# A change to a kernel

A Trainium2 kernel in Tile for eight cores. Each change is traced through the code before it is run; then its result is given, and at the end why.

## The inputs

From the reference program:

~~~python
D_MODEL = 2048
BATCH = 1
SEQ = 512
DEPTH = 1
HEAD_DIM = 128
SB_HEADS = 6
SB_WIDTH = SB_HEADS * HEAD_DIM
SC_GROUPS = 4
SC_WIDTH = SC_GROUPS * HEAD_DIM
GDN_HEADS = 6
GDN_WIDTH = GDN_HEADS * HEAD_DIM
D_MIX = SB_WIDTH + SC_WIDTH + GDN_WIDTH
SC_CONV = 3
GDN_CONV = 4
GDN_CHUNK = 64
SB_BLOCK = 128
D_FF = 4 * D_MODEL
RMS_EPS = 1e-6
L2_EPS = 1e-6
IN_DIM = 3 * SB_WIDTH + 3 * SC_WIDTH + 3 * GDN_WIDTH + GDN_WIDTH + 2 * GDN_HEADS
kernel_name = "hybrid_sb_conv_gdn_block"
_drawn_inputs = setup_float32
def setup_float32(seed: int = 0) -> dict:
    key = jax.random.key(0)
    ks = jax.random.split(key, 14)
    f32 = jnp.float32
    x = jax.random.normal(ks[0], (BATCH, SEQ, D_MODEL), f32)
    norm1_w = 1.0 + 0.02 * jax.random.normal(ks[1], (DEPTH, D_MODEL), f32)
    w_in = jax.random.normal(ks[2], (DEPTH, D_MODEL, IN_DIM), f32) * D_MODEL ** -0.5
    sc_conv_w = jax.random.normal(ks[3], (DEPTH, SC_CONV, SC_WIDTH), f32) * SC_CONV ** -0.5
    gdn_conv_w = jax.random.normal(ks[4], (DEPTH, GDN_CONV, 3 * GDN_WIDTH), f32) * GDN_CONV ** -0.5
    gdn_a_log = jnp.log(jax.random.uniform(ks[5], (DEPTH, GDN_HEADS), f32, 1.0, 16.0))
    dt = jnp.exp(jax.random.uniform(ks[6], (DEPTH, GDN_HEADS), f32, np.log(1e-3), np.log(1e-1)))
    gdn_dt_bias = dt + jnp.log(-jnp.expm1(-dt))
    gdn_norm_w = 1.0 + 0.02 * jax.random.normal(ks[7], (DEPTH, HEAD_DIM), f32)
    w_out = jax.random.normal(ks[8], (DEPTH, D_MIX, D_MODEL), f32) * D_MIX ** -0.5
    norm2_w = 1.0 + 0.02 * jax.random.normal(ks[9], (DEPTH, D_MODEL), f32)
    w_up = jax.random.normal(ks[10], (DEPTH, D_MODEL, D_FF), f32) * D_MODEL ** -0.5
    w_down = jax.random.normal(ks[11], (DEPTH, D_FF, D_MODEL), f32) * D_FF ** -0.5
    final_norm_w = 1.0 + 0.02 * jax.random.normal(ks[12], (D_MODEL,), f32)
    return {"x": x, "norm1_w": norm1_w, "w_in": w_in, "sc_conv_w": sc_conv_w,
            "gdn_conv_w": gdn_conv_w, "gdn_a_log": gdn_a_log, "gdn_dt_bias": gdn_dt_bias,
            "gdn_norm_w": gdn_norm_w, "w_out": w_out, "norm2_w": norm2_w, "w_up": w_up,
            "w_down": w_down, "final_norm_w": final_norm_w}
def setup_float32(seed=0):
    import zlib
    import numpy as np
    out = dict(_drawn_inputs(seed))
    spreads = {}
    factors = {'norm1_w': 2.745,
     'gdn_a_log': 3.216,
     'gdn_norm_w': 30.075,
     'norm2_w': 11.215,
     'final_norm_w': 8.488}
    for name, (base, spread) in spreads.items():
        noise = np.random.default_rng([zlib.crc32(name.encode()), seed]).standard_normal(out[name].shape)
        drawn = base * np.exp(spread * noise) if base else spread * noise
        out[name] = __import__('jax').numpy.asarray(drawn.astype(out[name].dtype))
    for name, factor in factors.items():
        out[name] = (out[name] * factor).astype(out[name].dtype)
    return out
def setup_inputs():
    return {k: jnp.asarray(v).astype(jnp.bfloat16) for k, v in setup_float32(0).items()}
~~~

## The kernel

This version passes the check below. Parts that the changes do not touch are left out, as marked.

~~~python
import contextlib
import numpy as np
import ml_dtypes
from concourse import mybir
import concourse.bass as bass
BF = mybir.dt.bfloat16
F32 = mybir.dt.float32
U16 = mybir.dt.uint16
ALU = mybir.AluOpType
ACT = mybir.ActivationFunctionType
GROUPS = [list(range(8))]
def input_shard_spec():
# ... lines 13 to 18 left out
def _consts():
# ... lines 20 to 22 left out
    mats["ident"] = (r == c)
    mats["triu"] = (r <= c)
    mats["sgt"] = (r > c)
    for s in (1, 2, 4, 8, 16, 32, 64):
        m = ((r // s) % 2 == 0) & (c // s == r // s + 1)
        mats["lv%d" % s] = m | (r == c)
# ... lines 29 to 35 left out
def kernel(tc, ins, outs):
    E = mybir.EngineType
    with (
        tc.sbuf_pool(name="sb", bufs=1) as sb,
        tc.psum_pool(name="ps", bufs=8) as pp,
# ... lines 41 to 45 left out
def _mixer(tc, ins, outs, sb, pp, order):
# ... lines 47 to 56 left out
    def psum(name, dt=F32):
        n = 512 if dt == F32 else 1024
        return pp.tile([128, n], dt, name=name, tag="ps")
    def bcast(dst, srct, **kw):
        with tc.collective(replica_groups=GROUPS, shared_outs=[dst], sems=1) as cc:
            inc = cc.remote_dma_broadcast_einops(dst, srct, remote_sem=cc.sems[0], **kw)
            cc.wait_inc(cc.sems[0], inc, acquire=[dst])
# ... lines 64 to 68 left out
    C = {n: cm[:, k, :] for k, n in enumerate(names)}
    ident = C["ident"]
# ... lines 71 to 73 left out
    for j in range(4):
        if j % 2 == 0:
            xt_ = sb.tile([128, 2, 4, 512], BF, name="x%d" % j, tag="A%d" % (j // 2))
        xp.append(xt_[:, j % 2])
# ... lines 78 to 90 left out
    for t in (1, 0, 2, 4, 3, 5):
        if t in (1, 2, 3):
            wpair = sb.tile([128, 2, 16, 128], BF, name="wp%d" % t, tag="wp%d" % (t - 1))
# ... lines 94 to 96 left out
    def load_w(dst, off, j, n=4):
        nc.sync.dma_start(out=dst[:, n * j:n * j + n, 0:128], in_=w_in[0, 128 * n * j:128 * n * (j + 1), bass.ds(off, 128)].rearrange("(k p) c -> p k c", p=128))
# ... lines 99 to 120 left out
    wout = sb.tile([128, 16, 256], BF, name="wout", tag="wout")
    nc.sync.dma_start(out=wout[:], in_=ins["w_out"][0].rearrange("(k p) c -> p k c", p=128))
# ... lines 123 to 130 left out
    NR = 12 + 6 + 1 + 2
# ... lines 132 to 136 left out
    nc.gpsimd.dma_start(out=abp[:, 0:1], in_=ins["gdn_a_log"][0:1, bass.ds(hh, 1)].to_broadcast((128, 1)))
    nc.gpsimd.dma_start(out=abp[:, 1:2], in_=ins["gdn_dt_bias"][0:1, bass.ds(hh, 1)].to_broadcast((128, 1)))
# ... lines 139 to 142 left out
    def const_tile(shape, v, name, dt=F32, eng=nc.vector):
        t = sb.tile(shape, dt, name=name)
        eng.memset(t[:], v)
# ... lines 146 to 149 left out
    ones = const_tile([128, 128], 1.0, "ones", BF)
# ... lines 151 to 161 left out
    nc.vector.tensor_copy(pm[:], predi[:].to_broadcast((128, 256)))
    ut = {}
    for t in range(3):
        ut[t] = sb.tile([128, 515], BF, name="u%d" % t)
        nc.vector.memset(ut[t][:, 0:3], 0.0)
    warm = psum("warm")
    for _ in range(9):
        nc.tensor.matmul(warm[:], ones[:], wz[:], start=True, stop=True)
    p1p = psum("p1p", BF)
    nc.tensor.transpose(p1p[:, 0:16], prow1[:], ident[0:16, 0:16])
# ... lines 172 to 176 left out
    def stats(j, blocks):
        for tb in blocks:
            jq = sb.tile([128, 512], BF, name="jq", tag="f%d" % tb)
            if tb < 3:
                nc.scalar.activation(jq[:], xp[j][:, tb, :], ACT.Square, accum_out=st[:, tb, j:j + 1])
            else:
                nc.vector.scalar_tensor_tensor(jq[:], xp[j][:, tb, :], 1.0, xp[j][:, tb, :], ALU.mult, ALU.mult, accum_out=st[:, tb, j:j + 1])
    def xpose(j):
        stats(j, (0, 1))
        for g in range(2):
            xtp = psum("xtp", BF)
            for kk in range(2):
                for tb in range(4):
                    nc.tensor.transpose(xtp[:, kk * 512 + tb * 128:kk * 512 + tb * 128 + 128], xp[j][:, tb, (2 * g + kk) * 128:(2 * g + kk + 1) * 128], ident)
            for kk in range(2):
                k = 4 * j + 2 * g + kk
                if k % 4 < 3:
                    nc.vector.tensor_scalar(hT(k), xtp[:, kk * 512:(kk + 1) * 512], pc1[:, k:k + 1], None, ALU.mult)
                else:
                    nc.scalar.activation(hT(k), xtp[:, kk * 512:(kk + 1) * 512], ACT.Copy, scale=pc1[:, k:k + 1])
# ... lines 197 to 200 left out
    def key(j):
        if j == 0:
            kps.append(psum("kps"))
        for k in range(4 * j, 4 * j + 4):
            nc.tensor.matmul(kps[0][:], wt[1][:, k, :], hT(k), start=(k == 0), stop=(k == 15))
    def tok(j):
        if j == 0:
            tps.extend(psum("tps%d" % tb) for tb in range(4))
# ... lines 209 to 220 left out
    pcolp = psum("pcolp", BF)
    nc.tensor.transpose(pcolp[:, 0:NR], prow[:], ident[0:NR, 0:NR])
    rsum = sb.tile([128, 4], F32, name="rsum")
    nc.vector.tensor_reduce(rsum[:], st[:], mybir.AxisListType.X, ALU.add)
    r1 = sb.tile([128, 4], F32, name="r1")
    nc.scalar.activation(r1[:], rsum[:], ACT.Ln, bias=e6[:], scale=1.0 / 2048)
    nc.scalar.activation(r1[:], r1[:], ACT.Exp, scale=-0.5)
    nea = sb.tile([128, 1], F32, name="nea")
    nc.scalar.activation(nea[:], abp[:, 0:1], ACT.Exp)
    dtb = sb.tile([128, 1], F32, name="dtb")
    nc.vector.tensor_copy(dtb[:], abp[:, 1:2])
    nc.vector.tensor_scalar(nea[:], nea[:], -1.0, None, ALU.mult)
    rhl = sb.tile([128, 2, 4], BF, name="rhl")
    nc.vector.tensor_copy(rhl[:, 0, :], r1[:])
    nc.vector.tensor_tensor(rhl[:, 1, :], r1[:], rhl[:, 0, :], ALU.subtract)
    rdg = []
    for u in range(2):
        rd = sb.tile([128, 4, 128], BF, name="rdg%d" % u, tag="h%d" % u)
        nc.vector.tensor_tensor(rd[:], ident.unsqueeze(1).to_broadcast((128, 4, 128)), rhl[:, u, :].unsqueeze(2).to_broadcast((128, 4, 128)), ALU.mult)
        rdg.append(rd)
    pcol = sb.tile([128, NR], F32, name="pcol")
    nc.vector.tensor_copy(pcol[:], pcolp[:, 0:NR])
    tok(2)
    key(3)
    rbp = psum("rbp")
    for u in range(2):
        nc.tensor.matmul(rbp[:], ones[:], rdg[u][:].rearrange("p a b -> p (a b)"), start=(u == 0), stop=(u == 1))
    rbc = sb.tile([128, 512], F32, name="rbc")
    nc.scalar.copy(rbc[:], rbp[:])
# ... lines 250 to 259 stand in the diff
        nc.vector.tensor_scalar(ab[:, :, tb], tps[tb][:, 128:130], r1[:, tb:tb + 1], None, ALU.mult)
    g1 = sb.tile([128, 4], F32, name="g1")
    nc.vector.tensor_scalar(g1[:], ab[:, 0, :], dtb[:, 0:1], 30.0, ALU.add, ALU.min)
    nc.scalar.activation(g1[:], g1[:], ACT.Exp)
    nc.scalar.activation(g1[:], g1[:], ACT.Ln, bias=one[:])
    gg = sb.tile([128, 4], F32, name="gg")
    nc.vector.scalar_tensor_tensor(gg[:], ab[:, 0, :], dtb[:, 0:1], g1[:], ALU.add, ALU.max)
    nc.vector.tensor_scalar(gg[:], gg[:], nea[:, 0:1], None, ALU.mult)
    ghl = sb.tile([128, 2, 4], BF, name="ghl")
    nc.vector.tensor_copy(ghl[:, 0, :], gg[:])
    nc.vector.tensor_tensor(ghl[:, 1, :], gg[:], ghl[:, 0, :], ALU.subtract)
    G = []
    for u in range(2):
        gt = sb.tile([128, 4, 128], BF, name="G%d" % u, tag="h%d" % u)
        nc.vector.tensor_tensor(
            gt[:], C["triu"].unsqueeze(1).to_broadcast((128, 4, 128)),
            ghl[:, u, :].unsqueeze(2).to_broadcast((128, 4, 128)), ALU.mult)
        G.append(gt)
    beta = sb.tile([128, 4], F32, name="beta")
    nc.scalar.activation(beta[:], ab[:, 1, :], ACT.Exp, scale=-1.0)
    sv = sb.tile([128, 4, 128], BF, name="sv")
    for tb in range(4):
        nc.scalar.activation(sv[:, tb, :], tps[tb][:, 0:128], ACT.Copy, scale=r1[:, tb:tb + 1])
    work = []
    def fill(n):
        for _ in range(min(n, len(work))):
            work.pop(0)()
    def queue_proj(t, done, h=None):
        box = []
        sl = slice(0, 512) if h is None else slice(h * 256, (h + 1) * 256)
        n = sl.stop - sl.start
        def mm(k):
            if k == 0:
                box.append(psum("proj%d" % t))
            nc.tensor.matmul(box[0][:, 0:n], wt[t][:, k, :], hT(k)[:, sl], start=(k == 0), stop=(k == 15))
            if k == 15:
# ... lines 296 to 323 stand in the diff
    def evac_z(ps, sl):
        h = sl.start // 256
        nc.vector.tensor_tensor(zraw[:, sl], ps[:, 0:256], rbc[:, sl], ALU.mult)
        e = sb.tile([128, 256], F32, name="ez%d" % h, tag="acc")
# ... lines 328 to 344 stand in the diff
    silu(cp, kT[:], "k")
    nc.vector.tensor_scalar(beta[:], beta[:], 1e30, 1.0, ALU.min, ALU.add)
    nc.vector.reciprocal(beta[:], beta[:])
    fill(9)
    dN = psum("dN")
    for c in range(4):
        for u in range(2):
            nc.tensor.matmul(dN[:, c * 128:(c + 1) * 128], G[u][:, c, :], C["sgt"], start=(u == 0), stop=(u == 1))
    Ds = sb.tile([128, 4, 128], BF, name="Ds", tag="h2")
    nc.scalar.activation(Ds[:].rearrange("p a b -> p (a b)"), dN[:], ACT.Exp)
    nc.vector.tensor_tensor(Ds[:], Ds[:], C["sgt"].unsqueeze(1).to_broadcast((128, 4, 128)), ALU.mult)
    dT = psum("dT")
    for u in range(2):
        nc.tensor.matmul(dT[:], C["sgt"], G[u][:].rearrange("p a b -> p (a b)"), start=(u == 0), stop=(u == 1))
    smp = psum("smp")
    for n, m in enumerate((C["triu"], C["sgt"], ones[:])):
        for u in range(2):
            nc.tensor.matmul(smp[:, 4 * n:4 * n + 4], m, ghl[:, u, :], start=(u == 0), stop=(u == 1))
    eg = sb.tile([128, 12], F32, name="eg")
    nc.scalar.activation(eg[:], smp[:, 0:12], ACT.Exp)
    fill(3)
    ksq = sb.tile([128, 512], BF, name="ksq", tag="ksq")
    nc.scalar.activation(ksq[:], kT[:], ACT.Square)
    kkp = psum("kkp")
    for c in range(4):
        nc.tensor.matmul(kkp[:, c * 128:(c + 1) * 128], kT[:, c * 128:(c + 1) * 128], kT[:, c * 128:(c + 1) * 128], start=True, stop=True)
    ssp = psum("ssp")
    for c in range(4):
        nc.tensor.matmul(ssp[:, c:c + 1], ksq[:, c * 128:(c + 1) * 128], ones[:, 0:1], start=True, stop=True)
    ssk = sb.tile([128, 4], F32, name="ssk")
    nc.vector.tensor_scalar(ssk[:], ssp[:, 0:4], 1e-6, None, ALU.add)
    nrk2 = sb.tile([128, 4], F32, name="nrk2")
    nc.vector.reciprocal(nrk2[:], ssk[:])
    nc.vector.scalar_tensor_tensor(nrk2[:], nrk2[:], -1.0, beta[:], ALU.mult, ALU.mult)
# ... lines 379 to 385 stand in the diff
    bcp = psum("bcp")
    for u in range(2):
        nc.tensor.matmul(bcp[:], ones[:], G[u][:].rearrange("p a b -> p (a b)"), start=(u == 0), stop=(u == 1))
    ebc = sb.tile([128, 512], BF, name="ebc")
    nc.scalar.activation(ebc[:], bcp[:], ACT.Exp)
    ktp = psum("ktp", BF)
    for c in range(4):
        nc.tensor.transpose(ktp[:, c * 128:(c + 1) * 128], kT[:, c * 128:(c + 1) * 128], ident)
    kbs = sb.tile([128, 4], F32, name="kbs")
    nkb = sb.tile([128, 4, 128], BF, name="nkb")
# ... lines 396 to 497 stand in the diff
        h, kbs_ = BANKS[bi]
        z = psum("z%d" % bi)
        zt.append(z)
        n = 0
        for i, kb in enumerate(kbs_):
            q0 = max(kb * 128, h * 256)
            w = (h + 1) * 256 - q0
            nc.tensor.matmul(z[:, n:n + w], sk_[:, kb * 128:(kb + 1) * 128], sq_[:, q0:q0 + w], start=(i == 0), stop=False, skip_group_check=True)
            if kb * 128 == q0:
                nc.tensor.matmul(z[:, n:n + 128], ident, C["mneg"], start=False, stop=False, skip_group_check=True)
            n += w
        t30 = sb.tile([128, 512], F32, name="t30_%d" % bi, tag=("e0", "e1", "acc")[bi])
        nc.vector.tensor_scalar(t30[:, 0:n], z[:, 0:n], 30.0, None, ALU.min)
        nc.scalar.activation(t30[:, 0:n], t30[:, 0:n], ACT.Exp)
        nc.scalar.activation(t30[:, 0:n], t30[:, 0:n], ACT.Ln, bias=one[:])
        sp_ = sb.tile([128, 512], BF, name="spt%d" % bi, tag="f%d" % bi)
        nc.vector.tensor_tensor(sp_[:, 0:n], z[:, 0:n], t30[:, 0:n], ALU.max)
        spt.append(sp_)
    def region(h, kb):
        bi = 0 if h == 0 else 1 + kb // 2
        q0 = max(kb * 128, h * 256)
        off = 0 if kb % 2 == 0 else 256
        return bi, off, q0, (h + 1) * 256 - q0
    def sb_sums(h):
        nk = 2 * h + 2
        for kb in range(nk):
            bi, off, q0, w = region(h, kb)
            for jb in range(kb, nk):
                bj, offj, qj, wj = region(h, jb)
                d = off + qj - q0
                nc.tensor.matmul(zt[bi][:, d:d + wj], C["ntri"] if jb == kb else nones[:], spt[bj][:, offj:offj + wj], start=False, stop=(jb == nk - 1), skip_group_check=True)
        for bi, (hb, kbs_) in enumerate(BANKS):
            if hb == h:
                n = 512 if kbs_ == (0, 1) and h == 1 else 384
                w_ = sb.tile([128, 512], BF, name="wT%d" % bi, tag="h%d" % bi)
                nc.scalar.activation(w_[:, 0:n], zt[bi][:, 0:n], ACT.Exp)
                wT.append(w_)
    ysend = [sb.tile([128, 2, 256], BF, name="ysend%d" % h) for h in range(2)]
    def sb_out(h):
        hsl = slice(h * 256, (h + 1) * 256)
        yp = psum("yp%d" % h)
        nk = 2 * h + 2
        for kb in range(nk):
            bi, off, q0, w = region(h, kb)
# ... lines 542 to 547 stand in the diff
        S = st_["S"]
        vnp = psum("vnp")
        st_["vnp"] = vnp
        nc.tensor.matmul(vnp[:, 0:128], TT[pr][:, cc_, :], vb[:, c, :], start=True, stop=(c == 0))
        if c > 0:
            nc.tensor.matmul(vnp[:, 0:128], nWT[:, c, :], S[:], start=False, stop=True)
        vn = sb.tile([128, 128], BF, name="vn%d" % c, tag="vn", bufs=2)
        nc.vector.tensor_copy(vn[:], vnp[:, 0:128])
        st_["vn"] = vn
    def scan_b(c):
        pr, cc_ = c // 2, c % 2
        S, vn, vnp = st_["S"], st_["vn"], st_["vnp"]
        if c < 3:
            nc.tensor.matmul(vnp[:, 128:256], kdc[:, c, :], vn[:], start=True, stop=True)
            Sn = sb.tile([128, 128], BF, name="S%d" % c, tag="S", bufs=2)
            if c == 0:
                nc.vector.tensor_copy(Sn[:], vnp[:, 128:256])
            else:
                nc.vector.scalar_tensor_tensor(Sn[:], S[:], eg[:, 8 + c:9 + c], vnp[:, 128:256], ALU.mult, ALU.add)
        if cc_ == 0:
            st_["op"] = psum("op")
        osl = st_["op"][:, cc_ * 128:(cc_ + 1) * 128]
        nc.tensor.matmul(osl, vn[:], AT[:, c, :], start=True, stop=(c == 0))
        if c > 0:
            nc.tensor.matmul(osl, S[:], qd[:, c * 128:(c + 1) * 128], start=False, stop=True)
        if c < 3:
            st_["S"] = Sn
    ozs = {}
    def norm_a(pr):
        hsl = slice(pr * 256, (pr + 1) * 256)
        op = st_["op"]
        osq = sb.tile([128, 256], BF, name="osq%d" % pr)
        nc.scalar.activation(osq[:], op[:, 0:256], ACT.Square)
        oz = sb.tile([128, 256], F32, name="oz%d" % pr, tag="oz%d" % pr)
        nc.vector.tensor_tensor(oz[:], op[:, 0:256], zg[:, hsl], ALU.mult)
        ozs[pr] = oz, osq
    def norm_b(pr):
        hsl = slice(pr * 256, (pr + 1) * 256)
        oz, osq = ozs[pr]
        mp = psum("mp")
        nc.tensor.matmul(mp[:, 0:256], c13[:], qsq[:, hsl], start=True, stop=False)
        nc.tensor.matmul(mp[:, 0:256], meanm[:], osq[:], start=False, stop=True)
        rr = sb.tile([128, 256], F32, name="rr%d" % pr, tag="rr%d" % pr)
        nc.scalar.activation(rr[:], mp[:, 0:256], ACT.Ln, bias=e10[:])
        nc.scalar.activation(rr[:], rr[:], ACT.Exp, scale=-0.5)
        nc.vector.tensor_tensor(oz[:], oz[:], sgz[pr][:], ALU.mult)
        nc.vector.tensor_tensor(ysend[pr][:, 0, :], oz[:], rr[:], ALU.mult)
        nc.vector.copy_predicated(ysend[pr][:, 0, :], pm[:], ysc[1][:, hsl])
    yT = []
    def send_y(h):
# ... lines 598 to 612 stand in the diff
        if part != 1:
            ops[h, m] = psum("op%d%d" % (h, m))
        ps = ops[h, m]
        for r in range(8) if part is None else range(4 * part, 4 * part + 4):
            for jj in range(2):
                kb = r if jj == 1 else (10 + r if r < 6 else r + 2)
                nc.tensor.matmul(ps[:, 0:256], wout[:, kb, msl], yT[h][:, r, jj, :], start=(r == 0 and jj == 0), stop=False)
        if part == 0:
            return
        for b in range(2):
            nc.tensor.matmul(ps[:, b * 128:(b + 1) * 128], xo[:, 2 * h + b, msl], ident, start=False, stop=(b == 1))
        if m == 0:
            xs1 = sb.tile([128, 2, 256], BF, name="xs1_%d" % h)
            xr = sb.tile([128, 2, 256], BF, name="xr1_%d" % h, tag=("f0", "f1")[h])
            ops[h] = xs1, xr
# ... lines 628 to 665 stand in the diff
        x1o = sb.tile([128, 4, 256], BF, name="x1o", tag="e0")
        def send_x(h):
            xf = sb.tile([128, 8, 2, 256], BF, name="x1T%d" % h, tag="A%d" % (2 + h))
            bcast(xf[:], ops[h][0][:], repeat="R p j t -> S p R j t")
            x1T.append(xf)
        def x_own(h):
            xtp1 = psum("xtp1", BF)
            for b in range(2):
                for m in range(2):
                    nc.tensor.transpose(xtp1[:, b * 256 + m * 128:b * 256 + (m + 1) * 128], ops[h][1][:, m, b * 128:(b + 1) * 128], ident)
            nc.vector.tensor_copy(x1o[:, 2 * h:2 * h + 2, :].rearrange("p a b -> p (a b)"), xtp1[:, 0:512])
        send_x(0)
        send_y(1)
        x_own(0)
        x1f = sb.tile([128, 4, 256], BF, name="x1f", tag="e1")
        fwp = psum("fwp")
        nc.tensor.matmul(fwp[:, 0:256], C["sel8"][0:8, :], fw8[:], start=True, stop=True)
        fw = sb.tile([128, 256], F32, name="fw")
        nc.scalar.copy(fw[:], fwp[:, 0:256])
        blk8f = sb.tile([128, 128], F32, name="blk8f")
        nc.vector.tensor_copy(blk8f[:], C["blk8"])
        act = [sb.tile([128, 8, 256], BF, name="act%d" % h) for h in range(2)]
        r2 = sb.tile([128, 4], F32, name="r2")
        s2 = sb.tile([128, 4], F32, name="s2")
        for h in range(2):
            for f in range(8):
# ... lines 692 to 697 stand in the diff
                    bcast(x1f[:], x1o[:], rearrange="R (S a) t e -> S (a R) t e")
                ps = psum("up")
                for k in range(16):
                    nc.tensor.matmul(ps[:, 0:256], wup[:, k, f * 128:(f + 1) * 128], x1T[h][:, k // 2, k % 2, :], start=(k == 0), stop=(k == 15))
                rl = sb.tile([128, 256], F32, name="rl", tag=("oz0", "oz1", "rr0")[f % 3])
                nc.scalar.activation(rl[:], ps[:, 0:256], ACT.Relu)
                nc.vector.tensor_tensor(act[h][:, f, :], rl[:], rl[:], ALU.mult)
                if h == 1 and f == 2:
                    for b in range(4):
                        jk = sb.tile([128, 256], BF, name="jk", tag="jk", bufs=2)
                        nc.scalar.activation(jk[:], x1f[:, b, :], ACT.Square, accum_out=s2[:, b:b + 1])
                if h == 1 and f == 4:
                    s2p = psum("s2p")
                    nc.tensor.matmul(s2p[:, 0:4], blk8f[:], s2[:], start=True, stop=True)
                    nc.vector.tensor_scalar(r2[:], s2p[:, 0:4], 1.0 / 2048, 1e-6, ALU.mult, ALU.add)
                    nc.vector.reciprocal(r2[:], r2[:])
        rcvs = {}
# ... lines 715 to 721 stand in the diff
                for f in range(8):
                    wv = wdn[f // 2][:, f % 2, :]
                    if last:
                        mv = wv.rearrange("p (c u e) -> p c u e", c=8, u=2)[:, (n % 2) * 4:(n % 2) * 4 + 4, n // 2, :]
                    else:
                        mv = wv[:, n * 512:(n + 1) * 512]
                    nc.tensor.matmul(ps[:], act[b // 2][:, f, (b % 2) * 128:(b % 2) * 128 + 128], mv, start=(f == 0), stop=(f == 7))
                    if f == 2 and b > 0 and n == 2:
                        fin_a(b - 1)
                    if f == 2 and b > 0 and n == 3:
                        fin_b(b - 1)
                        send_out(b - 1)
                dst = part[:, n // 2, (n % 2) * 4:(n % 2) * 4 + 4, :].rearrange("p c e -> p (c e)") if last else part[:, n * 512:(n + 1) * 512]
                if n % 2 == 0:
                    nc.vector.tensor_copy(dst, ps[:])
                else:
                    nc.scalar.copy(dst, ps[:])
                if last and n % 2 == 1:
                    bcast(rcv[:, n // 2], part[:, n // 2], rearrange="R (S a) c e -> S (a c) R e")
            if not last:
                bcast(rcv[:], part[:], rearrange="R (S a) (c e) -> S (a c) R e", sizes={"e": 256})
        fins = {}
        def fin_a(b):
            last = b == 3
            rcv = rcvs[b]
            x2 = sb.tile([128, 256], F32, name="x2", tag="x2", bufs=2)
            fp = psum("fp")
            for u in range(2):
                usl = slice(u * 128, (u + 1) * 128)
                if u == 0 or last:
                    for r in range(8):
                        nc.tensor.matmul(fp[:, usl], ident, rcv[:, u, r, :] if last else rcv[:, r, usl], start=(r == 0), stop=(r == 7))
                    src = fp[:, usl]
                else:
                    fs = sb.tile([128, 128], F32, name="fs", tag="rr1")
                    nc.vector.tensor_reduce(fs[:], rcv[:, :, usl].rearrange("p r e -> p e r"), mybir.AxisListType.X, ALU.add)
                    src = fs[:]
                nc.vector.scalar_tensor_tensor(x2[:, usl], src, r2[:, b:b + 1], x1f[:, b, usl], ALU.mult, ALU.add)
            ss = sb.tile([128, 1], F32, name="ss", tag="ss", bufs=2)
            jk2 = sb.tile([128, 256], BF, name="jk2", tag="jk", bufs=2)
            nc.scalar.activation(jk2[:], x2[:], ACT.Square, accum_out=ss[:])
            fins[b] = x2, ss
        def fin_b(b):
            x2, ss = fins[b]
            fsp = psum("fsp")
            nc.tensor.matmul(fsp[:, 0:1], blk8f[:], ss[:], start=True, stop=True)
            rf = sb.tile([128, 1], F32, name="rf", tag="rf", bufs=2)
            nc.scalar.activation(rf[:], fsp[:, 0:1], ACT.Ln, bias=e6[:], scale=1.0 / 2048)
            nc.scalar.activation(rf[:], rf[:], ACT.Exp, scale=-0.5)
            of = sb.tile([128, 256], BF, name="of", tag="of", bufs=2)
            nc.vector.scalar_tensor_tensor(of[:], x2[:], rf[:, 0:1], fw[:], ALU.mult, ALU.mult)
            fins[b] = of
        def send_out(b):
            of = fins[b]
            oall = sb.tile([128, 8, 256], BF, name="oall%d" % b, tag=("oal", "wtok")[b % 2])
            bcast(oall[:], of[:], repeat="R p e -> S p R e")
# ... lines 778 to 786 left out
~~~

## The check

Each version is built for the chip and then run in the instruction-level simulator with its race detector on. The run must end, and the outputs must be finite and agree with the reference within bounds. A version can fail by a data race, a semaphore race, a deadlock, NaN or inf, wrong values, a read of memory that it has not written, or a refusal by the build. The simulator fills memory that was never written with NaN and refuses most reads of bytes that still belong to an earlier tile. Tile gives a tile its slot at its first write; tiles of one tag take their slots in the order in which the code first writes them, while other ready work may be reordered; a deadlock over slots is found when the kernel is built.

## Change 1, to the kernel above

~~~diff
--- before.py
+++ after.py
@@ -250,10 +250,10 @@
     tok(3)
     order.close()
     order.enter_context(tc.manual_schedule(engines={E.PE, E.Pool, E.SP}))
-    diag = sb.tile([128, 12, 128], BF, name="diag")
-    for k in (4, 5, 6, 7, 0, 1, 2, 3, 8, 9, 10, 11):
+    diag = sb.tile([128, 8, 128], BF, name="diag")
+    for k in (4, 5, 6, 7, 8, 9, 10, 11):
         eng = nc.vector if 4 <= k < 8 else nc.gpsimd
-        eng.tensor_scalar(diag[:, k, :], ident, pcol[:, k:k + 1], None, ALU.mult)
+        eng.tensor_scalar(diag[:, k - 4, :], ident, pcol[:, k:k + 1], None, ALU.mult)
     nc.vector.tensor_tensor(ut[1][:, 3:515], kps[0][:], rbc[:], ALU.mult)
     ab = sb.tile([128, 2, 4], F32, name="ab")
     for tb in range(4):
@@ -296,28 +296,28 @@
                 done(box[0], sl)
         for k in range(16):
             work.append(lambda k=k: mm(k))
-    def conv(t):
+    def conv(t, c0=0, n=512):
         ps = psum("conv%d" % t)
         for i in range(4):
-            nc.tensor.matmul(ps[:], diag[:, 4 * t + i, :], ut[t][:, i:i + 512], start=(i == 0), stop=(i == 3))
+            nc.tensor.matmul(ps[:, 0:n], diag[:, 4 * t + i - 4, :], ut[t][:, c0 + i:c0 + i + n], start=(i == 0), stop=(i == 3))
         return ps
     def sigmoid(src, name, n=512):
-        e = sb.tile([128, n], F32, name=name, tag="acc")
+        e = sb.tile([128, n], F32, name=name, tag="acc", bufs=1)
         nc.scalar.activation(e[:], src, ACT.Exp, scale=-1.0)
         nc.vector.tensor_scalar(e[:], e[:], 1e30, None, ALU.min)
         nc.scalar.activation(e[:], e[:], ACT.Ln, bias=one[:])
         nc.scalar.activation(e[:], e[:], ACT.Exp, scale=-1.0)
         return e
-    def silu(cp, dst, name):
-        e = sigmoid(cp[:], "e" + name)
-        nc.vector.tensor_tensor(dst, cp[:], e[:], ALU.mult)
+    def silu(cp, dst, name, n=512):
+        e = sigmoid(cp[:, 0:n], "e" + name, n)
+        nc.vector.tensor_tensor(dst, cp[:, 0:n], e[:], ALU.mult)
     def evac_u(t):
-        return lambda ps, sl: nc.vector.tensor_tensor(ut[t][:, 3:515], ps[:], rbc[:], ALU.mult)
+        return lambda ps, sl: nc.vector.tensor_tensor(ut[t][:, 3 + sl.start:3 + sl.stop], ps[:, 0:sl.stop - sl.start], rbc[:, sl], ALU.mult)
     sq_ = sb.tile([128, 512], BF, name="sbq")
     sk_ = sb.tile([128, 512], BF, name="sbk")
     zraw = sb.tile([128, 512], BF, name="zraw")
     def evac_sq(ps, sl):
-        nc.vector.scalar_tensor_tensor(sq_[:], ps[:], 128.0 ** -0.5, rbc[:], ALU.mult, ALU.mult)
+        nc.vector.scalar_tensor_tensor(sq_[:, sl], ps[:, 0:256], 128.0 ** -0.5, rbc[:, sl], ALU.mult, ALU.mult)
     def evac_sk(ps, sl):
         nc.vector.tensor_tensor(sk_[:, sl], ps[:, 0:256], rbc[:, sl], ALU.mult)
     sgz = [None, None]
@@ -328,17 +328,17 @@
         nc.vector.tensor_scalar(e[:], zraw[:, sl], -80.0, None, ALU.max)
         nc.scalar.activation(e[:], e[:], ACT.Exp, scale=-1.0)
         nc.scalar.activation(e[:], e[:], ACT.Ln, bias=one[:])
-        sgz[h] = sb.tile([128, 256], F32, name="sgz%d" % h, tag=("ch", "ksq")[h])
+        sgz[h] = sb.tile([128, 256], F32, name="sgz%d" % h, tag=("e1", "ksq")[h])
         nc.scalar.activation(sgz[h][:], e[:], ACT.Exp, scale=-1.0)
         nc.vector.tensor_scalar(zg[:, sl], zraw[:, sl], pcol[:, 18:19], None, ALU.mult)
-        nc.vector.tensor_tensor(ysc[0][:, sl], accs[0][:, sl], sk_[:, sl], ALU.mult)
-        nc.vector.tensor_tensor(ysc[1][:, sl], accs[1][:, sl], zraw[:, sl], ALU.mult)
     ysc = [sb.tile([128, 512], BF, name="ysc%d" % j) for j in range(2)]
     accs = [None, None]
     zg = sb.tile([128, 512], BF, name="zg")
     queue_proj(0, evac_u(0))
-    queue_proj(2, evac_u(2))
-    queue_proj(4, evac_sq)
+    queue_proj(2, evac_u(2), 0)
+    queue_proj(4, evac_sq, 0)
+    queue_proj(5, evac_sk, 0)
+    queue_proj(3, evac_z, 0)
     fill(4)
     cp = conv(1)
     kT = sb.tile([128, 512], BF, name="kT")
@@ -379,7 +379,7 @@
     nM = sb.tile([128, 4, 128], BF, name="nM", tag="h3")
     for c in range(4):
         nc.vector.scalar_tensor_tensor(nM[:, c, :], kkp[:, c * 128:(c + 1) * 128], nrk2[:, c:c + 1], Ds[:, c, :], ALU.mult, ALU.mult)
-    fill(3)
+    fill(6)
     DTi = sb.tile([128, 4, 128], BF, name="DTi")
     nc.scalar.activation(DTi[:].rearrange("p a b -> p (a b)"), dT[:], ACT.Exp)
     nc.gpsimd.tensor_tensor(DTi[:], DTi[:], C["triu"].unsqueeze(1).to_broadcast((128, 4, 128)), ALU.mult)
@@ -396,102 +396,14 @@
     kdc = sb.tile([128, 4, 128], BF, name="kdc")
     ktv = ktp[:, 0:512].rearrange("p (c d) -> p c d", c=4)
     fill(4)
-    TT = [None, None]
-    Tn = [None, None]
-    qT = sb.tile([128, 512], BF, name="qT")
-    qsq = sb.tile([128, 512], BF, name="qsq")
-    qd = sb.tile([128, 512], BF, name="qd")
-    AT = sb.tile([128, 4, 128], BF, name="AT")
-    vT = sb.tile([128, 512], BF, name="vT", tag="ksq")
-    vb = sb.tile([128, 4, 128], BF, name="vb")
-    rk = sb.tile([128, 4], F32, name="rk")
-    for s in (1, 2, 4, 8, 16, 32, 64):
-        Rs = []
-        for pr in range(2):
-            rp = psum("rp")
-            for c in range(2):
-                sl = slice(c * 128, (c + 1) * 128)
-                rhs = ident if s == 1 else TT[pr][:, c, :]
-                nc.tensor.matmul(rp[:, sl], ident, ident, start=True, stop=False)
-                nc.tensor.matmul(rp[:, sl], nM[:, 2 * pr + c, :], rhs, start=False, stop=True)
-            R = sb.tile([128, 2, 128], BF, name="R_%d_%d" % (s, pr), tag="R%d" % pr, bufs=2)
-            nc.vector.tensor_tensor(
-                R[:], rp[:, 0:256].rearrange("p (c d) -> p c d", c=2),
-                C["lv%d" % s].unsqueeze(1).to_broadcast((128, 2, 128)), ALU.mult)
-            Rs.append(R)
-            fill(1)
-        if s == 1:
-            nc.vector.tensor_tensor(kbs[:], nrk2[:], eg[:, 0:4], ALU.mult)
-            nc.vector.tensor_tensor(nkb[:], ktv, kbs[:].unsqueeze(2).to_broadcast((128, 4, 128)), ALU.mult)
-        if s == 2:
-            nc.vector.tensor_tensor(kdc[:], ktv, eg[:, 4:8].unsqueeze(2).to_broadcast((128, 4, 128)), ALU.mult)
-        for pr in range(2):
-            R = Rs[pr]
-            tp = psum("tp")
-            for c in range(2):
-                if s > 1:
-                    nc.tensor.matmul(tp[:, c * 128:(c + 1) * 128], Tn[pr][:, c, :], R[:, c, :], start=True, stop=True)
-            if s < 64:
-                for c in range(2):
-                    rhs = ident if s == 1 else Tn[pr][:, c, :]
-                    nc.tensor.matmul(tp[:, 256 + c * 128:256 + (c + 1) * 128], R[:, c, :], rhs, start=True, stop=True)
-            if s == 1:
-                TT[pr] = R
-            else:
-                nt = sb.tile([128, 2, 128], BF, name="TT_%d_%d" % (s, pr), tag="TT%d" % pr, bufs=2)
-                nc.scalar.copy(nt[:].rearrange("p a b -> p (a b)"), tp[:, 0:256])
-                TT[pr] = nt
-            if s < 64:
-                nt2 = sb.tile([128, 2, 128], BF, name="T_%d_%d" % (s, pr), tag="T%d" % pr, bufs=2)
-                cpy = nc.scalar.copy if pr == 0 else nc.vector.tensor_copy
-                cpy(nt2[:].rearrange("p a b -> p (a b)"), tp[:, 256:512])
-                Tn[pr] = nt2
-            fill(1)
-        if s == 1:
-            cq = conv(0)
-            silu(cq, qT[:], "q")
-        if s == 4:
-            nc.scalar.activation(qsq[:], qT[:], ACT.Square, scale=1.024)
-            nc.gpsimd.tensor_tensor(qd[:], qT[:], ebc[:], ALU.mult)
-            qkp = psum("qkp")
-            for c in range(4):
-                nc.tensor.matmul(qkp[:, c * 128:(c + 1) * 128], kT[:, c * 128:(c + 1) * 128], qT[:, c * 128:(c + 1) * 128], start=True, stop=True)
-            nc.vector.tensor_tensor(AT[:].rearrange("p a b -> p (a b)"), qkp[:], DTi[:].rearrange("p a b -> p (a b)"), ALU.mult)
-            nc.scalar.activation(rk[:], ssk[:], ACT.Ln)
-            nc.scalar.activation(rk[:], rk[:], ACT.Exp, scale=-0.5)
-            nc.vector.tensor_tensor(rk[:], rk[:], beta[:], ALU.mult)
-        if s == 8:
-            cv = conv(2)
-            silu(cv, vT[:], "v")
-        if s == 32:
-            vtp = psum("vtp", BF)
-            for c in range(4):
-                nc.tensor.transpose(vtp[:, c * 128:(c + 1) * 128], vT[:, c * 128:(c + 1) * 128], ident)
-            nc.vector.tensor_tensor(vb[:], vtp[:, 0:512].rearrange("p (c d) -> p c d", c=4), rk[:].unsqueeze(2).to_broadcast((128, 4, 128)), ALU.mult)
-    fill(len(work))
-    nWT = sb.tile([128, 4, 128], BF, name="nWT")
-    for pr in range(2):
-        wp = psum("wp")
-        for c in range(2):
-            nc.tensor.matmul(wp[:, c * 128:(c + 1) * 128], nkb[:, 2 * pr + c, :], TT[pr][:, c, :], start=True, stop=True)
-        nc.scalar.copy(nWT[:, 2 * pr:2 * pr + 2, :].rearrange("p a b -> p (a b)"), wp[:, 0:256])
-    def sc_acc(j, a0, a1):
-        ch = sb.tile([128, 514], BF, name="ch%d" % j, tag="ch")
-        nc.gpsimd.memset(ch[:, 0:2], 0.0)
-        nc.gpsimd.tensor_tensor(ch[:, 2:514], a0, a1, ALU.mult)
-        acc = sb.tile([128, 512], F32, name="acc%d" % j)
-        tmp = sb.tile([128, 512], F32, name="tmp%d" % j, tag="tmp")
-        scl = 128.0 ** 0.5 if j == 1 else 1.0
-        nc.gpsimd.tensor_scalar(acc[:], ch[:, 0:512], pcol[:, 12 + 3 * j:13 + 3 * j], scl, ALU.mult, ALU.mult)
-        for i in (1, 2):
-            nc.gpsimd.tensor_scalar(tmp[:], ch[:, i:i + 512], pcol[:, 12 + 3 * j + i:13 + 3 * j + i], scl, ALU.mult, ALU.mult)
-            nc.gpsimd.tensor_tensor(acc[:], acc[:], tmp[:], ALU.add)
-        return acc
-    accs[0] = sc_acc(0, ut[0][:, 3:515], ut[1][:, 3:515])
-    accs[1] = sc_acc(1, sq_[:], ut[2][:, 3:515])
-    for h in range(2):
-        queue_proj(5, evac_sk, h)
-        queue_proj(3, evac_z, h)
+    def pool_fma(dst, src, w, n):
+        tmp = sb.tile([128, n], F32, name="tmp", tag="tmp")
+        nc.gpsimd.tensor_scalar(tmp[:], src, w, None, ALU.mult)
+        nc.gpsimd.tensor_tensor(dst, dst, tmp[:], ALU.add)
+    cq = sb.tile([128, 512], F32, name="cq", tag="e0")
+    nc.gpsimd.tensor_scalar(cq[:], ut[0][:, 0:512], pcol[:, 0:1], None, ALU.mult)
+    for i in (1, 2, 3):
+        pool_fma(cq[:], ut[0][:, i:i + 512], pcol[:, i:i + 1], 512)
     BANKS = [(0, (0, 1)), (1, (0, 1)), (1, (2, 3))]
     zt, spt, wT = [], [], []
     def sb_z(bi):
@@ -542,6 +454,113 @@
             nc.tensor.matmul(yp[:, 256 - w:256], sv[:, kb, :], wT[bi][:, off:off + w], start=(kb == 0), stop=(kb == nk - 1))
         nc.scalar.copy(ysend[h][:, 1, :], yp[:, 0:256])
         nc.vector.copy_predicated(ysend[h][:, 1, :], pm[:], ysc[0][:, hsl])
+    TT = [None, None]
+    Tn = [None, None]
+    qT = sb.tile([128, 512], BF, name="qT")
+    qsq = sb.tile([128, 512], BF, name="qsq")
+    qd = sb.tile([128, 512], BF, name="qd")
+    AT = sb.tile([128, 4, 128], BF, name="AT")
+    vT = sb.tile([128, 512], BF, name="vT", tag="ksq")
+    vb = sb.tile([128, 4, 128], BF, name="vb")
+    rk = sb.tile([128, 4], F32, name="rk")
+    def v_out(h):
+        vtp = psum("vtp", BF)
+        for c in range(2):
+            nc.tensor.transpose(vtp[:, c * 128:(c + 1) * 128], vT[:, h * 256 + c * 128:h * 256 + (c + 1) * 128], ident)
+        nc.vector.tensor_tensor(vb[:, 2 * h:2 * h + 2, :], vtp[:, 0:256].rearrange("p (c d) -> p c d", c=2), rk[:, 2 * h:2 * h + 2].unsqueeze(2).to_broadcast((128, 2, 128)), ALU.mult)
+    for s in (1, 2, 4, 8, 16, 32, 64):
+        Rs = []
+        for pr in range(2):
+            rp = psum("rp")
+            for c in range(2):
+                sl = slice(c * 128, (c + 1) * 128)
+                rhs = ident if s == 1 else TT[pr][:, c, :]
+                nc.tensor.matmul(rp[:, sl], ident, ident, start=True, stop=False)
+                nc.tensor.matmul(rp[:, sl], nM[:, 2 * pr + c, :], rhs, start=False, stop=True)
+            R = sb.tile([128, 2, 128], BF, name="R_%d_%d" % (s, pr), tag="R%d" % pr, bufs=2)
+            nc.vector.tensor_tensor(
+                R[:], rp[:, 0:256].rearrange("p (c d) -> p c d", c=2),
+                C["lv%d" % s].unsqueeze(1).to_broadcast((128, 2, 128)), ALU.mult)
+            Rs.append(R)
+            fill(2)
+        if s == 1:
+            nc.vector.tensor_tensor(kbs[:], nrk2[:], eg[:, 0:4], ALU.mult)
+            nc.vector.tensor_tensor(nkb[:], ktv, kbs[:].unsqueeze(2).to_broadcast((128, 4, 128)), ALU.mult)
+        if s == 2:
+            nc.vector.tensor_tensor(kdc[:], ktv, eg[:, 4:8].unsqueeze(2).to_broadcast((128, 4, 128)), ALU.mult)
+        for pr in range(2):
+            R = Rs[pr]
+            tp = psum("tp")
+            for c in range(2):
+                if s > 1:
+                    nc.tensor.matmul(tp[:, c * 128:(c + 1) * 128], Tn[pr][:, c, :], R[:, c, :], start=True, stop=True)
+            if s < 64:
+                for c in range(2):
+                    rhs = ident if s == 1 else Tn[pr][:, c, :]
+                    nc.tensor.matmul(tp[:, 256 + c * 128:256 + (c + 1) * 128], R[:, c, :], rhs, start=True, stop=True)
+            if s == 1:
+                TT[pr] = R
+            else:
+                nt = sb.tile([128, 2, 128], BF, name="TT_%d_%d" % (s, pr), tag="TT%d" % pr, bufs=2)
+                nc.scalar.copy(nt[:].rearrange("p a b -> p (a b)"), tp[:, 0:256])
+                TT[pr] = nt
+            if s < 64:
+                nt2 = sb.tile([128, 2, 128], BF, name="T_%d_%d" % (s, pr), tag="T%d" % pr, bufs=2)
+                cpy = nc.scalar.copy if pr == 0 else nc.vector.tensor_copy
+                cpy(nt2[:].rearrange("p a b -> p (a b)"), tp[:, 256:512])
+                Tn[pr] = nt2
+            fill(2)
+        if s == 2:
+            silu(conv(2, 0, 256), vT[:, 0:256], "v0", 256)
+        if s == 4:
+            silu(cq, qT[:], "q")
+            nc.scalar.activation(rk[:], ssk[:], ACT.Ln)
+            nc.scalar.activation(rk[:], rk[:], ACT.Exp, scale=-0.5)
+            nc.vector.tensor_tensor(rk[:], rk[:], beta[:], ALU.mult)
+        if s == 8:
+            v_out(0)
+        if s == 32:
+            sb_z(0)
+        if s == 16:
+            nc.scalar.activation(qsq[:], qT[:], ACT.Square, scale=1.024)
+            nc.gpsimd.tensor_tensor(qd[:], qT[:], ebc[:], ALU.mult)
+            qkp = psum("qkp")
+            for c in range(4):
+                nc.tensor.matmul(qkp[:, c * 128:(c + 1) * 128], kT[:, c * 128:(c + 1) * 128], qT[:, c * 128:(c + 1) * 128], start=True, stop=True)
+            nc.vector.tensor_tensor(AT[:].rearrange("p a b -> p (a b)"), qkp[:], DTi[:].rearrange("p a b -> p (a b)"), ALU.mult)
+    fill(len(work))
+    nWT = sb.tile([128, 4, 128], BF, name="nWT")
+    for pr in range(2):
+        wp = psum("wp")
+        for c in range(2):
+            nc.tensor.matmul(wp[:, c * 128:(c + 1) * 128], nkb[:, 2 * pr + c, :], TT[pr][:, c, :], start=True, stop=True)
+        nc.scalar.copy(nWT[:, 2 * pr:2 * pr + 2, :].rearrange("p a b -> p (a b)"), wp[:, 0:256])
+    chs = [sb.tile([128, 514], BF, name="ch%d" % j) for j in range(2)]
+    scw = sb.tile([128, 6], F32, name="scw")
+    nc.gpsimd.tensor_scalar(scw[:, 0:3], pcol[:, 12:15], 1.0, None, ALU.mult)
+    nc.gpsimd.tensor_scalar(scw[:, 3:6], pcol[:, 15:18], 128.0 ** 0.5, None, ALU.mult)
+    for j in range(2):
+        accs[j] = sb.tile([128, 512], F32, name="sacc%d" % j)
+        nc.gpsimd.memset(chs[j][:, 0:2], 0.0)
+    def sc_acc(j, h):
+        a0, a1 = (ut[0], ut[1]) if j == 0 else (sq_, ut[2])
+        sl = slice(h * 256, h * 256 + 256)
+        us = slice(h * 256 + 3, h * 256 + 259)
+        nc.gpsimd.tensor_tensor(chs[j][:, 2 + h * 256:258 + h * 256], a0[:, us] if j == 0 else a0[:, sl], a1[:, us], ALU.mult)
+        nc.gpsimd.tensor_scalar(accs[j][:, sl], chs[j][:, sl], scw[:, 3 * j:3 * j + 1], None, ALU.mult)
+        for i in (1, 2):
+            pool_fma(accs[j][:, sl], chs[j][:, h * 256 + i:h * 256 + i + 256], scw[:, 3 * j + i:3 * j + i + 1], 256)
+    def sc_out(h):
+        sl = slice(h * 256, h * 256 + 256)
+        nc.vector.tensor_tensor(ysc[0][:, sl], accs[0][:, sl], sk_[:, sl], ALU.mult)
+        nc.vector.tensor_tensor(ysc[1][:, sl], accs[1][:, sl], zraw[:, sl], ALU.mult)
+    sc_acc(0, 0)
+    sc_acc(1, 0)
+    sc_acc(0, 1)
+    queue_proj(2, evac_u(2), 1)
+    queue_proj(4, evac_sq, 1)
+    queue_proj(5, evac_sk, 1)
+    queue_proj(3, evac_z, 1)
     st_ = {"S": None}
     def scan_a(c):
         pr, cc_ = c // 2, c % 2
@@ -598,15 +617,13 @@
         yf = sb.tile([128, 8, 2, 256], BF, name="yT%d" % h, tag="yT%d" % h)
         bcast(yf[:], ysend[h][:], repeat="R p j t -> S p R j t")
         yT.append(yf)
-    def dummy(n):
-        d = psum("dummy")
-        for _ in range(n):
-            nc.tensor.matmul(d[:], ones[:], sq_[:], start=True, stop=True)
     wdn = []
-    for q in range(4):
-        wd = sb.tile([128, 2, 2048], BF, name="wdn%d" % q, tag=("A0", "A1", "wp0", "wp1")[q])
+    def load_wdn(q):
+        wd = sb.tile([128, 2, 2048], BF, name="wdn%d" % q, tag=("A0", "A1", "wp0", "wout")[q])
         nc.sync.dma_start(out=wd[:], in_=ins["w_down"][0, 256 * q:256 * q + 256, :].rearrange("(k p) c -> p k c", p=128))
         wdn.append(wd)
+    for q in range(3):
+        load_wdn(q)
     ops = {}
     def out_proj(h, m, part=None):
         msl = slice(m * 128, (m + 1) * 128)
@@ -628,38 +645,40 @@
         xs1, xr = ops[h]
         nc.scalar.activation(xs1[:, m, :], ps[:, 0:256], ACT.Copy, scale=pcol[:, 19 + m:20 + m])
         nc.vector.tensor_copy(xr[:, m, :], ps[:, 0:256])
-    fill(4)
     scan_a(0)
+    fill(5)
+    scan_b(0)
+    sb_sums(0)
     fill(6)
-    scan_b(0)
-    fill(6)
-    sb_z(0)
     scan_a(1)
     fill(5)
+    sc_out(0)
+    sb_out(0)
     scan_b(1)
-    fill(6)
-    scan_a(2)
-    fill(5)
     norm_a(0)
-    sb_sums(0)
-    scan_b(2)
     fill(6)
     norm_b(0)
-    sb_out(0)
+    send_y(0)
+    silu(conv(2, 256, 256), vT[:, 256:512], "v1", 256)
     fill(10)
-    send_y(0)
+    sc_acc(1, 1)
+    fill(16)
+    v_out(1)
     sb_z(1)
     sb_z(2)
+    scan_a(2)
+    fill(8)
+    scan_b(2)
+    fill(4)
     scan_a(3)
-    fill(12)
+    fill(len(work))
     scan_b(3)
-    fill(4)
-    dummy(6)
     out_proj(0, 0)
     out_proj(0, 1)
     norm_a(1)
     sb_sums(1)
     norm_b(1)
+    sc_out(1)
     sb_out(1)
     def rest():
         x1T = []
@@ -692,6 +711,7 @@
                 if h == 0 and f == 2:
                     out_proj(1, 0)
                     out_proj(1, 1)
+                    load_wdn(3)
                     send_x(1)
                 if h == 0 and f == 3:
                     x_own(1)
@@ -715,7 +735,7 @@
         def down(b):
             last = b == 3
             part = sb.tile([128, 2, 8, 128] if last else [128, 2048], BF, name="part%d" % b, tag=("wp2", "yT0")[b % 2])
-            rcv = sb.tile([128, 2, 8, 128] if last else [128, 8, 256], BF, name="rcv%d" % b, tag=("yT1", "wout")[b % 2])
+            rcv = sb.tile([128, 2, 8, 128] if last else [128, 8, 256], BF, name="rcv%d" % b, tag=("yT1", "wp1")[b % 2])
             rcvs[b] = rcv
             for n in range(4):
                 ps = psum("dn")
~~~

### Trace

1. The hunks in order.
 - `diag` shrinks from 12 to 8 slices, indexed `k - 4`.
 - `conv`, `sigmoid`, `silu`, `evac_u` and `evac_sq` take column ranges; tag "acc" gets `bufs=1`.
 - `evac_z` loses its two `ysc` writes, and `sgz[0]` moves from tag "ch" to "e1".
 - Projections 2, 4, 5 and 3 are queued as half 0 first. `fill(3)` becomes `fill(6)`.
 - The q convolution moves to Pool (`cq`, tag "e0"). The inversion loop moves below the sb functions, with `fill(2)`, `v_out` and `sb_z(0)` inside.
 - `sc_acc` is split by half, and `sc_out` is new. The half 1 projections are queued after the loop.
 - `dummy` goes. `wdn[3]` moves to tag "wout" and is loaded late.
 - The scan sequence is rewritten, with `sc_out(0)` and `sc_out(1)` placed in it.
 - `rcv1` and `rcv3` move to tag "wp1".

2. `diag`: k runs over 4..11 and writes slices 0..7. `conv(1)` reads `4 * t + i - 4` = 0..3 and `conv(2)` reads 4..7. `conv(0)` has no caller left. The indices close.

3. Is each half projection emitted before its readers? The first queue holds 16 items each for 0, 2h0, 4h0, 5h0 and 3h0, 80 in all. Fills before `cq` are 4 + 9 + 3 + 6 + 4 = 26.
 - Projection 0 ends at item 16, so `cq`'s reads of `ut[0][:, i:i + 512]` follow its evacuation.
 - Each trip of the s loop adds 8: 34, 42, 50, 58, 66, 74, then the rest.
 - `conv(2, 0, 256)` sits at the end of s = 2, at 42, and needs 32. It reads columns 0..258 of `ut[2]`: 0..2 come from the memset and 3..258 from `evac_u` half 0.
 - `sb_z(0)` at s = 32, at 74, needs `sq_` (48) and `sk_` (64).
 - `evac_z` half 0 falls in s = 64.
 All counts suffice.

4. The second queue holds 2h1, 4h1, 5h1 and 3h1, 64 items.
 - Fills 5, 6, 5 and 6 reach 22 before `conv(2, 256, 256)`, which needs 16.
 - `fill(10)` reaches 32, exactly what `sc_acc(1, 1)` needs for `sq_[:, 256:512]`.
 - `fill(16)` reaches 48, exactly what `sb_z(2)` needs for `sk_[:, 256:512]`.
 - `fill(8)` and `fill(4)` reach 60, and `fill(len(work))` finishes 64, which emits `evac_z` half 1 before `norm_b(1)` reads `sgz[1]`.

5. Do the moved tags form a slot cycle?
 - "e0": `cq` is last read by `silu(cq, qT[:], "q")` at s = 4; `t30_0` follows at s = 32.
 - "e1": `sgz[0]` is last read in `norm_b(0)`, which stands before `sb_z(1)`, the writer of `t30_1`.
 - "ksq": `vT` is last read in `v_out(1)`, before `sgz[1]` is written at item 64.
 - "acc": `ev1`, `t30_2` and `ez1` come in that order, each used up where it is made.
 - "wout": `load_wdn(3)` stands after `out_proj(1, 1)`, the last reader of `wout`.
 - "wp1": its weights are t = 2 and t = 4, both used up by item 32 of the second queue, long before `down(1)`.
 No later tile is needed to free an earlier one.

6. `sc_acc` columns: half 0 writes `chs` 2..257 and reads up to 257, with 0..1 from the memset. Half 1 writes 258..513 and reads 256..513; 256 and 257 come from half 0. `accs[j]` halves are both written before use. The Pool operands are all SBUF, as the Trainium skill's PSUM page requires, since GpSimd has no PSUM access: `ut`, `sq_`, `pcol` and `scw` are SBUF tiles.

7. `v_out(0)` at s = 8 reads `rk`, made at s = 4, and `vT[:, 0:256]`, made at s = 2. `v_out(1)` precedes `scan_a(2)`, which reads `vb[:, 2, :]`. `AT` and `qd` are made at s = 16, before any scan.

8. With the `ysc` writes gone from `evac_z`, who writes `ysc` before each reader? The only writers left are in `sc_out(h)`: `ysc[0][:, sl]` and `ysc[1][:, sl]`. The readers are `nc.vector.copy_predicated(ysend[pr][:, 0, :], pm[:], ysc[1][:, hsl])` in `norm_b` and the same form with `ysc[0]` in `sb_out`.
 - Half 0: `sc_out(0)` stands before `sb_out(0)`, `norm_a(0)` and `norm_b(0)`. `sk_` and `zraw` half 0 and both `accs` half 0 are made earlier. This half closes.
 - Half 1: the printed order is `norm_a(1)`, `sb_sums(1)`, `norm_b(1)`, `sc_out(1)`, `sb_out(1)`. So `norm_b(1)` reads `ysc[1][:, 256:512]` while its only writer is emitted one call later.

9. Could something else have filled those bytes, or could scheduling repair the order? `ysc[1]` is written by `sc_out(0)` in columns 0..255 only; no memset or DMA among the printed lines names it. Tile derives dependencies from code order, so the later write becomes write-after-read behind the copy. Both are on Vector, and the reader goes first on every legal schedule. The source columns therefore hold no value written by this kernel. Before the change, `evac_z` half 1 wrote them inside the fills ahead of `norm_b(1)`.

10. The consequence: the copy's source operand is 256 columns of never-written SBUF, NaN in the simulator. Where `pm` selects it, that NaN would go into `ysend[1]` and on through `send_y(1)` to every core. `sb_out(1)` itself is sound, since `sc_out(1)` precedes it.

11. Weighing: counts, tags and indices hold elsewhere, and no certain build fault shows. The read of `ysc[1][:, 256:512]` in `norm_b(1)` before `sc_out(1)` is certain on every schedule. NaN further on is its consequence, so the first failure should be the read of unwritten memory.

Verdict before the run: it reads memory that it has not written, or goes out of bounds (chance of passing: 4 in 100).

### Result

The version read memory that it had not written, or went out of bounds.

~~~text
concourse.bass_interp.WorkerFailure: Worker process crashed during simulation: 1 (exit code 1), 2 (exit code 1), 3 (exit code 1), 4 (exit code 1), 5 (exit code 1), 6 (exit code 1), 7 (exit code 1), 8 (exit code 1)
Worker 1 raised RuntimeError: Attempt to read data for sbuf tensor ysc1_489 (id: 77) accessed memory that's uninitialized
(The other workers' errors are in this exception's `raised`, and on stderr.)
~~~

## Trying a fix

Steps 8 and 9 found this fault: the tensor `ysc1_489` in the message is `ysc[1]`, whose half 1 `norm_b(1)` reads before `sc_out(1)` writes it. A repair must put that write before both readers; half 0 already has this order.

~~~diff
--- before.py
+++ after.py
@@ -678,6 +678,6 @@
     norm_a(1)
     sb_sums(1)
+    sc_out(1)
     norm_b(1)
-    sc_out(1)
     sb_out(1)
     def rest():
~~~

Everything `sc_out(1)` reads is emitted by then: both `accs` halves by `sc_acc(0, 1)` and `sc_acc(1, 1)`, `sk_` and `zraw` by `fill(len(work))`. The swap adds no tile and changes no count or tag. The remaining risk is a fault that the early stop hid, in the later `wdn3`, `rcv1` or `rcv3` slots or in the numbers; the recounted tags make that the smaller weight. Chance of passing: 85 in 100.

The patched version passed the check.

The words "both readers" above are too wide for `ysc[1]`: in half 1 only `norm_b(1)` reads it, and `sb_out(1)` reads `ysc[0]`, which was written in time before the patch as well. The run confirms that the read is gone and that the outputs agree within bounds; the patched version was not run on a chip. The patch cures the fault and keeps every part of the change. It gives up one freedom: `sc_out(1)`, its `ysc[0]` multiply included, now stands ahead of `norm_b(1)` in code order. Right after `fill(len(work))` would serve as well, since all its inputs are emitted by then.

## Why change 1 failed

Tile takes dependencies from code order, so a write that stands after a read becomes a write after the read, never its source. Before the change `evac_z` wrote both `ysc` halves, and the fills emptied the queue ahead of the reader. A chip would be harmed too (not run): on cores where `pm` selects, stale bytes would go into `ysend[1]` and through the exchange.

The trace in hindsight. Steps 8 and 9 decided it, and both hold: they listed the writers left for `ysc`, compared the two calls, and showed that Tile cannot reorder them.

Recounted: 80 first-queue items; 26 popped before `cq`; 34, 42, 50, 58, 66, 74 after the loop trips up to s = 32; then 22, 32, 48, 56, 60 and 64 in the second queue.

The pairing of weights in "wp1" in step 5 leans on left-out lines. The pass of the patched version settles the slot, column and space doubts for the build and simulator only. Step 10's spread of NaN was never reached, because the read itself was refused.

To carry over. When a change moves a write to another place in the code, list every reader of each tile it writes, part by part, and check that for each part the new write precedes the first reader in code order.
